# A change to a kernel

A Trainium2 kernel in raw Bass. Each change is traced through the code before it is run; then its result is given, and at the end why.

## The inputs

From the reference program:

~~~python
D_MODEL = 1024
BATCH = 1
SEQ = 1024
DEPTH = 1
DEC_BATCH = 1
DEC_SEQ = 32
PAST_LEN = 2048
CHUNK = 64
N_META = 16
D_LRU = 512
LRU_BLOCKS = 8
LRU_BLOCK = D_LRU // LRU_BLOCKS
CONV_W = 4
LRU_C = 8.0
MLSTM_HEADS = 4
MLSTM_HEAD_DIM = 128
D_MLSTM = MLSTM_HEADS * MLSTM_HEAD_DIM
D_MIX = D_LRU + D_MLSTM
D_IN = 2 * D_LRU + 4 * D_MLSTM + 2 * MLSTM_HEADS
PEER_HEADS = 8
PEER_KEYS = 128
PEER_EXPERTS = PEER_KEYS * PEER_KEYS
PEER_QDIM = 256
PEER_HALF = PEER_QDIM // 2
PEER_TOPK = 16
PEER_BLOCK = 128
EPS = 1e-6
kernel_name = 'hymba_rglru_mlstm_peer_stream_step'
~~~

The reference program's inputs, by name, type and shape:

~~~text
x_prompt: float32 [1, 1024, 1024]
x_sample: float32 [1, 32, 1024]
state_conv: float32 [1, 1, 3, 512]
state_lru: float32 [1, 1, 512]
state_mlstm_c: float32 [1, 1, 4, 128, 128]
state_mlstm_n: float32 [1, 1, 4, 128]
state_mlstm_m: float32 [1, 1, 4]
meta_tokens: float32 [16, 1024]
w_in: float32 [1, 1024, 3080]
b_gates: float32 [1, 8]
conv_w: float32 [1, 4, 512]
conv_b: float32 [1, 512]
lru_wa: float32 [1, 8, 64, 64]
lru_ba: float32 [1, 512]
lru_wx: float32 [1, 8, 64, 64]
lru_bx: float32 [1, 512]
lru_lambda: float32 [1, 512]
mlstm_norm: float32 [1, 512]
w_out: float32 [1, 1024, 1024]
norm_mix: float32 [1, 1024]
norm_ffn: float32 [1, 1024]
peer_wq: float32 [1, 1024, 2048]
peer_keys1: float32 [1, 128, 128]
peer_keys2: float32 [1, 128, 128]
peer_u: float32 [1, 16384, 1024]
peer_v: float32 [1, 16384, 1024]
norm_final: float32 [1024]
~~~

## The kernel

This version passes the check below. Parts that the changes do not touch are left out, as marked.

~~~python
import numpy as np
import concourse.bass as bass
from concourse import mybir
from contextlib import ExitStack
D_MODEL = 1024
SEQ = 1024
SAMPLE = 32
META = 16
D_LRU = 512
HEADS = 4
HEAD = 128
CONV_W = 4
D_IN = 2 * D_LRU + 4 * HEADS * HEAD + 2 * HEADS
PEER_HEADS = 8
TOPK = 16
P = 128
CM = D_MODEL // P
FT = D_LRU // P
BLOCKS = SEQ // P
EPS = 1e-6
GELU_CUBIC = 0.044715
# ... lines 22 to 28 stand in the diff
VECS = 5 * FT + CM
MASKED = -1.0e30
HEAD_TICKS = TOPK
BLOCK_TICKS = PEER_HEADS * HEAD_TICKS
COPY_LAG = 2
QUERY_TICKS = 7
# ... lines 35 to 40 stand in the diff
T_XL, T_GATES, T_GL, T_Q, T_K, T_V, T_O = 37, 43, 45, 52, 59, 66, 73
T_CONV = 44
T_ROWS = 46
T_GELU = 51
T_LRU = 55
T_CHUNK = 74
# ... lines 47 to 52 stand in the diff
MIXER_LEAD = 3
def spread(ap, axis, n):
    shape = list(ap.shape)
    shape[axis] = n
    return ap.to_broadcast(shape)
def is_count(v, number):
    return isinstance(v, int) and v == number
def program(nc, x_prompt, x_sample, meta, w_in, vecs, conv_w, b_gates, lru_wa, lru_wx, w_out, ffn_row, final_row,
            wq, keys, peer_u, peer_v, conv0, lru0, c0, m0, y_prompt, y_sample, conv_out, lru_out, c_out, m_out):
    fp32, u32 = mybir.dt.float32, mybir.dt.uint32
    ALU, ACT, AX = mybir.AluOpType, mybir.ActivationFunctionType, mybir.AxisListType
    ctx = ExitStack()
    with ctx:
        def sb(name, shape, dt=fp32):
            return ctx.enter_context(nc.sbuf_tensor(name, shape, dt))
        def sem(name):
            return ctx.enter_context(nc.semaphore(name))
        win = sb("win", [P, CM, D_IN])
        wout = sb("wout", [P, CM, D_MODEL])
# ... lines 72 to 92 stand in the diff
        dots = sb("dots", [P, PEER_HEADS * TOPK])
        coef = dots
        gl_a = sb("gl_a", [P, TOPK])
        gl_b = sb("gl_b", [P, TOPK])
        wv = sb("wv", [P, SETS, SAMPLE])
        idxv = sb("idxv", [P, P], u32)
# ... lines 99 to 101 left out
        h = sb("h", [P, D_MODEL])
        xn = sb("xn", [P, D_MODEL])
        xT = sb("xT", [P, CM, P])
        xl = sb("xl", [P, FT, CONV_W - 1 + P])
        G = sb("G", [P, FT, P])
        xc = sb("xc", [P, FT, P])
        qk = sb("qk", [P, 2 * FT, P])
        t34 = sb("t34", [P, 2 * FT, P])
        vt = sb("vt", [P, HEADS, HEAD + 1])
# ... lines 111 to 117 stand in the diff
        stat = sb("stat", [P, 9])
# ... lines 119 to 126 stand in the diff
        sigo = qk[:, 0:FT, :]
        t3, t4 = t34[:, 0:FT, :], t34[:, FT:2 * FT, :]
        t1 = xn[:, 0:512].rearrange("p (f t) -> p f t", f=FT)
        t2 = xn[:, 512:1024].rearrange("p (f t) -> p f t", f=FT)
# ... lines 131 to 137 stand in the diff
        choice = kflat
        temps_s, rows_s = ring[:, QUERY_SLOTS + 1, :], ring[:, QUERY_SLOTS + 2, :]
        xT_s = temps_s[:, 0:CM * SAMPLE].rearrange("p (c t) -> p c t", c=CM)
        qrow_s = temps_s[:, 256:512]
        q2_s = temps_s[:, 512:768].rearrange("p (f t) -> p f t", f=2)
        choice_s = ring[:, QUERY_SLOTS, 0:512]
        rowbuf = {"xl": rows_s[:, 0:512], "k": rows_s[:, 512:1024], "gates": temps_s[:, 768:768 + 2 * HEADS],
                  "gl": ring[:, QUERY_SLOTS, 0:512], "q": ring[:, QUERY_SLOTS, 512:1024]}
        BOTH = SAMPLE + META
        def wq_s(ft):
            return ring[:, ft % QUERY_SLOTS, :].rearrange("p (c t) -> p c t", c=CM)
        acc = ctx.enter_context(nc.psum_tensor("acc", [P, D_MODEL], fp32))
        xcur = ctx.enter_context(nc.psum_tensor("xcur", [P, D_MODEL], fp32))
        bank = [ctx.enter_context(nc.psum_tensor(f"bank{b}", [P, 512], fp32)) for b in range(4)]
        bA, bB, bC, bD = bank
        def by4(b):
            return b[:, :].rearrange("p (f t) -> p f t", f=FT)
        def pair(b):
            return b[:, 0:2 * (HEAD + 1)].rearrange("p (h e) -> p h e", h=2)
        s_small = sem("s_small")
        s_rows_bc = sem("s_rows_bc")
        s_state_in = sem("s_state_in")
        s_win = [sem(f"s_win{g}") for g in range(7)]
# ... lines 161 to 166 stand in the diff
        s_y_out = sem("s_y_out")
        s_state_out = sem("s_state_out")
        s_blocks = sem("s_blocks")
        s_const = sem("s_const")
        s_pool = sem("s_pool")
        s_setup = sem("s_setup")
        s_setup_e, s_setup_l, s_setup_a = sem("s_setup_e"), sem("s_setup_l"), sem("s_setup_a")
        s_reset = sem("s_reset")
        s_xcur = sem("s_xcur")
        s_dot, s_arg, s_gexp, s_coef = sem("s_dot"), sem("s_arg"), sem("s_gexp"), sem("s_coef")
        s_wv, s_vsum, s_acc0 = sem("s_wv"), sem("s_vsum"), sem("s_acc0")
        s_idx_ps, s_idxv, s_coef_ps, s_coefv, s_takes = sem("s_idx_ps"), sem("s_idxv"), sem("s_coef_ps"), sem("s_coefv"), sem("s_takes")
        s_acc_out, s_rstd_y, s_y = sem("s_acc_out"), sem("s_rstd_y"), sem("s_y")
        s_xn, s_xt_ps, s_xt = sem("s_xn"), sem("s_xt_ps"), sem("s_xt")
        s_xl_ps, s_xl, s_xc = sem("s_xl_ps"), sem("s_xl"), sem("s_xc")
        s_gl_ps, s_gl, s_gl_arg, s_gl_exp = sem("s_gl_ps"), sem("s_gl"), sem("s_gl_arg"), sem("s_gl_exp")
        s_ri_ps, s_ri_exp, s_ri1, s_i, s_r, s_a, s_m2, s_mult, s_lru = (sem(f"s_{n}") for n in ("ri_ps", "ri_exp", "ri1", "i", "r", "a", "m2", "mult", "lru"))
        s_q_ps, s_q, s_k_ps, s_k, s_v_ps, s_v = (sem(f"s_{n}") for n in ("q_ps", "q", "k_ps", "k", "v_ps", "v"))
        s_g_ps, s_fneg, s_fabs, s_fln, s_mrow, s_rows = (sem(f"s_{n}") for n in ("g_ps", "fneg", "fabs", "fln", "mrow", "rows"))
        s_dg, s_cols_ps, s_cols, s_bc_ps, s_qd, s_wmask, s_w = (sem(f"s_{n}") for n in ("dg", "cols_ps", "cols", "bc_ps", "qd", "wmask", "w"))
        s_kt_ps, s_kw, s_s_ps, s_p, s_num_ps, s_num, s_c_ps, s_c = (sem(f"s_{n}") for n in ("kt_ps", "kw", "s_ps", "p", "num_ps", "num", "c_ps", "c"))
        s_o_ps, s_o, s_o1, s_so, s_hsq, s_hrs, s_ym, s_ym_ps, s_ymT = (sem(f"s_{n}") for n in ("o_ps", "o", "o1", "so", "hsq", "hrs", "ym", "ym_ps", "ymT"))
        s_out_ps, s_h2, s_rstd2, s_xn2, s_x2_ps, s_x2 = (sem(f"s_{n}") for n in ("out_ps", "h2", "rstd2", "xn2", "x2_ps", "x2"))
        s_qp_ps, s_q2, s_score, s_topk, s_gmax, s_gate, s_sel = (sem(f"s_{n}") for n in ("qp_ps", "q2", "score", "topk", "gmax", "gate", "sel"))
        s_qs_tile, s_qrow, s_qs_ps, s_q2s, s_score_s = (sem(f"s_{n}") for n in ("qs_tile", "qrow", "qs_ps", "q2s", "score_s"))
        s_rows_ps, s_rowbuf = sem("s_rows_ps"), sem("s_rowbuf")
        s_ffn_ps = sem("s_ffn_ps")
        s_pool_turn, s_dve_turn, s_sp_turn = sem("s_pool_turn"), sem("s_dve_turn"), sem("s_sp_turn")
        s_dve, s_act = sem("s_dve"), sem("s_act")
        def streams_before(b):
            return 0 if b is None else b + 1
        def experts_before(b):
            return 0 if b is None else b * P + SAMPLE
        def heads_before(b):
            return 0 if b is None else b * PEER_HEADS + SAMPLE // TOPK
        def n_experts(b):
            return SAMPLE if b is None else P
        def column(b, e):
            return P - SAMPLE + e if b is None else e
# ... lines 206 to 258 left out
        def _(sp):
            w_cols = w_in.rearrange("(c p) n -> p c n", p=P)
            def load_win(g):
                lo, hi = 512 * g, min(512 * g + 512, D_IN)
                sp.dma_start(win[:, :, lo:hi], w_cols[:, :, lo:hi]).then_inc(s_win[g], 16)
            def held():
                sp.sem_inc(s_sp_turn, 1)
            def load_wq(b, tiles):
                for ft in tiles:
                    if ft < 2:
                        sp.wait_ge(s_ym_ps, streams_before(b) + 1)
                    else:
                        sp.wait_ge(s_qp_ps, b * 16 + ft - 1)
                    held()
                    sp.dma_start(wq_buf[ft % 2][:, :, :], wq[ft]).then_inc(s_wq[ft % 2], 16)
            def store_states(stream, v, w):
                sp.wait_ge(s_lru, v + 1)
                sp.dma_start(conv_out[stream], xl[:, :, 0:CONV_W - 1]).then_inc(s_state_out, 16)
                sp.dma_start(lru_out[stream], hst[:, :]).then_inc(s_state_out, 16)
                sp.wait_ge(s_c, v + 1)
                sp.dma_start(c_out[stream], C[:, :, :]).then_inc(s_state_out, 16)
                sp.dma_start(m_out[stream], mst[:, :]).then_inc(s_state_out, 16)
            def store_y(b, dst):
                sp.wait_ge(s_y, streams_before(b) + 1)
                held()
                sp.dma_start(dst, xn[0:n_experts(b), :]).then_inc(s_y_out, 16)
            def load_x(b, block):
                sp.wait_ge(s_xcur, streams_before(b))
                held()
                sp.wait_ge(s_y_out, 16 * b)
                held()
                sp.dma_start(xn[:, :], block).then_inc(s_x, 16)
            sp.dma_start(xn[0:SAMPLE, :], x_sample).then_inc(s_x, 16)
            sp.dma_start(xn[SAMPLE:BOTH, :], meta).then_inc(s_x, 16)
            sp.dma_start(vec[:, :], vecs).then_inc(s_small, 16)
            sp.dma_start(cw[:, :, :], conv_w).then_inc(s_small, 16)
            sp.dma_start(bg[:, :], b_gates).then_inc(s_small, 16)
            sp.dma_start(keysT[:, :, :], keys).then_inc(s_small, 16)
            load_win(0)
            sp.dma_start(xl[:, :, 0:CONV_W - 1], conv0).then_inc(s_state_in, 16)
            sp.dma_start(hst[:, :], lru0).then_inc(s_state_in, 16)
            sp.dma_start(C[:, :, :], c0).then_inc(s_state_in, 16)
            sp.dma_start(mst[:, :], m0).then_inc(s_state_in, 16)
            for half in range(2):
                lo = half * 64
                sp.dma_start(wa[lo:lo + 64, :, :], lru_wa[half]).then_inc(s_blocks, 16)
# ... lines 305 to 330 stand in the diff
            sp.wait_ge(s_y_out, 16 * (BLOCKS + 1))
        @block.gpsimd
        def _(pool):
            pool.memset(ident[:, :], 0.0).then_inc(s_pool, 1)
            pool.memset(mask[:, :], 0.0).then_inc(s_pool, 1)
            pool.memset(rep[:, :], 0.0).then_inc(s_pool, 1)
            pool.memset(ones4[:, :], 1.0).then_inc(s_const, 1)
# ... lines 338 to 342 left out
            pool.affine_select(out=ident[:, :], in_=ident[:, :], compare_op=ALU.not_equal, fill=1.0, base=0,
# ... lines 344 to 346 left out
            for q in range(COPIES):
                pool.affine_select(out=rep[:, :], in_=rep[:, :], compare_op=ALU.not_equal, fill=1.0,
                                   base=-SAMPLE * q, pattern=[[-1, SAMPLE]], channel_multiplier=1).then_inc(s_pool, 1)
                pool.wait_ge(s_pool, 4 + q)
            U, V = 0, 1
            def gathers(order, held):
# ... lines 353 to 355 left out
                for which, b, e in order:
                    if which == U and e % TOPK == 0:
                        pool.wait_ge(s_sel, heads_before(b) + e // TOPK + 1)
                    if which == V and b is not None and e % TOPK == 0:
# ... lines 360 to 365 left out
                    if b is None and which == U and e == QUERY_SLOTS:
                        pool.wait_ge(s_sel, SAMPLE // TOPK)
# ... lines 368 to 388 left out
        def _(pe):
            def mm(out, lhsT, rhs, start=True, stop=True):
                return nc.tensor.matmul(out, lhsT, rhs, start=start, stop=stop)
# ... lines 392 to 399 left out
            def project_part(v, n, b, lo, part, name):
# ... lines 401 to 404 left out
                if part == FT - 1:
                    pe.wait_ge(s_rowbuf, rows_count(name))
                    mine = tokens_of(v, n)
# ... lines 408 to 410 left out
            def mixer(v, w, n, full, tick, b=None):
                if tick == T_XT:
# ... lines 413 to 417 left out
                    if looped(v):
                        pe.wait_ge(s_q2, (w - 1) * 16)
# ... lines 420 to 444 left out
                if tick == T_GATES + 1:
                    if n == P:
                        last = project(bB[0:HEADS, P:P + n], D_IN - HEADS, HEADS, n)
                    else:
                        pe.wait_ge(s_rowbuf, rows_count("gates"))
                        mine = tokens_of(v, n)
# ... lines 451 to 508 left out
                if tick == T_V + 1:
# ... lines 510 to 517 left out
                    mm(bD[:, 16:20], spread(ones4[:, :], 1, P), dg4[:, :]).then_inc(s_cols_ps, 1)
# ... lines 519 to 540 left out
                if full and tick == T_CHUNK + 7:
                    pe.wait_ge(s_qd, w + 1)
                    pe.wait_ge(s_p, w + 1)
                    for f in range(HEADS):
                        out = pair(bank[f // 2])[0:n, f % 2, :]
                        mm(out, t3[0:n, f, 0:n], vt[0:n, f, :], stop=False)
                        last = mm(out, t2[:, f, 0:n], C[:, f, :], start=False)
                    last.then_inc(s_num_ps, 1)
                if tick == T_CHUNK + 10:
                    if b is not None:
# ... lines 551 to 557 left out
                    for f in range(HEADS):
                        last = mm(pair(bank[2 + f // 2])[:, f % 2, :], kw[tokens_of(v, n), f, :], vt[tokens_of(v, n), f, :])
# ... lines 560 to 562 left out
                if tick == T_OUT - 2:
                    pe.wait_ge(s_ym, w + 1)
                    pe.wait_ge(s_c, v + 1)
                    for f in range(HEADS):
                        last = nc.tensor.transpose(by4(bC)[:, f, 0:n], t1[0:n, f, :], ident[0:n, 0:n])
                    last.then_inc(s_ym_ps, 1)
                if tick - T_OUT in OUT_PARTS:
# ... lines 570 to 576 left out
                    for half in range(2):
                        last = mm(bank[half][0:n, :], y, wout[:, c, 512 * half:512 * half + 512], start=c == 0, stop=c == CM - 1)
                    if c == CM - 1:
                        last.then_inc(s_out_ps, 1)
                if tick == T_NORM2 - 1:
                    if is_count(v, 0):
                        pe.wait_ge(s_rows_bc, 32)
                    pe.wait_ge(s_ymT, w + 1)
                    pe.wait_ge(s_c, v + 1)
# ... lines 586 to 592 stand in the diff
                    for c in range(CM):
                        last = nc.tensor.transpose(by4(bank[2 + c // 4])[:, c % 4, 0:n], xn[0:n, c * P:(c + 1) * P], ident[0:n, 0:n])
                    last.then_inc(s_x2_ps, 1)
            def query(b, head, step):
                half, part = divmod(step, 2)
                if not 0 <= step < 4:
                    return
                ft = 2 * head + half
# ... lines 601 to 613 stand in the diff
                    last.then_inc(s_qp_ps, 1)
                else:
                    if half == 0 and head >= 1:
                        pe.wait_ge(s_topk, heads_before(b) + head)
                    pe.wait_ge(s_q2, b * 16 + ft + 1)
                    mm(bA[:, P * half:P * half + P], q2[:, half, :], keysT[:, half, :]).then_inc(s_score, 1)
            def query_sample(tick):
                ft = tick - T_SAMPLE_Q
                if 0 <= ft < 2 * PEER_HEADS:
                    if ft == 0:
                        pe.wait_ge(s_x2, 1)
                    pe.wait_ge(s_wq_s[ft % QUERY_SLOTS], ft // QUERY_SLOTS * 16 + 16)
                    group, at = divmod(ft, 2 * COPIES)
                    q, half = divmod(at, 2)
                    out = acc[SAMPLE * q:SAMPLE * q + SAMPLE, 512 * group + P * half:512 * group + P * half + P]
                    for c in range(CM):
                        last = mm(out, xT_s[:, c, :], wq_s(ft)[:, c, :], start=c == 0, stop=c == CM - 1)
                    last.then_inc(s_qs_tile, 1)
                for group in range(2):
                    if tick == T_SAMPLE_Q + 8 * group + 9:
                        pe.wait_ge(s_qrow, group + 1)
                        for half in range(2):
                            last = nc.tensor.transpose(acc[:, 512 * group + 256 + P * half:512 * group + 256 + P * half + P],
                                                       qrow_s[:, P * half:P * half + P], ident[:, :])
                        last.then_inc(s_qs_ps, 1)
                    if tick == T_SAMPLE_Q + 8 * group + 11:
                        pe.wait_ge(s_q2s, group + 1)
# ... lines 641 to 646 stand in the diff
                pe.wait_ge(s_topk, 2)
                for half in range(2):
                    last = mm(acc[0:n, 512 * half:512 * half + 512], ident[0:n, 0:n], h[0:n, 512 * half:512 * half + 512], stop=False)
                last.then_inc(s_acc0, 1)
            def add_residual(b, tick):
# ... lines 652 to 654 left out
                if g == 0:
                    pe.wait_ge(s_h2, streams_before(b) + 1)
                for half in range(2):
                    lo = SAMPLE * ((g + GROUPS // 2 * half) % GROUPS)
                    last = mm(acc[lo:lo + SAMPLE, 512 * half:512 * half + 512], ident[:, SAMPLE * g:SAMPLE * g + SAMPLE],
# ... lines 660 to 662 left out
            def spread_rows(out, values, done):
                for g in range(GROUPS):
                    last = mm(spread_of(out)[:, g, :], takes[:, g, :], values)
                last.then_inc(done, 1)
            def spread_choice(b, head):
                if is_count(b, 0) and head == 0:
# ... lines 669 to 673 left out
                else:
                    copied = (b - 1) * PEER_HEADS + (min(at, 0) + BLOCK_TICKS - 2) // TOPK
# ... lines 676 to 678 left out
            def spread_coef(b, g, tick, more):
                pe.wait_ge(s_coef, heads_before(b) + g + 1)
                if spread_bank(tick) is bB:
                    at = TOPK * g + TOPK + 1
                    seen = sum(1 for head in range(PEER_HEADS) if spread_tick(head) <= at)
                    if b < BLOCKS - 1:
                        seen += sum(1 for head in range(PEER_HEADS) if spread_tick(head) + BLOCK_TICKS <= at)
# ... lines 686 to 696 left out
            def expert_sum(b, j):
# ... lines 698 to 701 left out
                final = j == n - 1 if b is None else j >= n - GROUPS
                opens = b is not None and j < GROUPS
                if b is not None and j == 0:
                    pe.wait_ge(s_acc_out, streams_before(b))
                for half in range(2):
                    lo = 0 if b is None else SAMPLE * ((j + GROUPS // 2 * half) % GROUPS)
                    last = mm(acc[lo:lo + SAMPLE, 512 * half:512 * half + 512], wv[:, j % SETS, :],
                              ring[:, slot, 512 * half:512 * half + 512], start=opens, stop=final)
                last.then_inc(s_vsum, 1)
            def beside(b, tick, more):
                for head in range(PEER_HEADS):
                    query(b, head, tick + BLOCK_TICKS - query_start(head))
# ... lines 714 to 717 left out
                if more:
                    mixer(b + 3, b + 2, P, True, tick, b)
                    for head in range(PEER_HEADS):
                        query(b + 1, head, tick - query_start(head))
                        if tick - BLOCK_TICKS == spread_tick(head):
                            spread_choice(b + 1, head)
            for tick in range(T_MIXER, BLOCK_TICKS):
                mixer(0, 0, SAMPLE, True, tick)
            for tick in range(T_MIXER, BLOCK_TICKS):
# ... lines 727 to 729 left out
            for step in range(LAG + MIXER_LEAD):
                if MIXER_LEAD <= step < SAMPLE - LAG + MIXER_LEAD:
                    expert_sum(None, step - MIXER_LEAD)
                for t in range(T_MIXER + MIXER_PACE * step, T_MIXER + MIXER_PACE * (step + 1)):
                    mixer(2, 1, P, True, t)
                    for head in range(PEER_HEADS):
                        if t < BLOCK_TICKS:
                            query(0, head, t - query_start(head))
                        if t < BLOCK_TICKS and t - BLOCK_TICKS == spread_tick(head):
                            spread_choice(0, head)
            for tick in range(LAG):
                expert_sum(None, SAMPLE - LAG + tick)
# ... lines 742 to 747 stand in the diff
                for tick in range(LAG):
                    expert_sum(b, P - LAG + tick)
                    if tick == 1:
                        spread_coef(b, PEER_HEADS - 1, tick, False)
# ... lines 752 to 760 stand in the diff
                    spread_coef(b, PEER_HEADS - 1, tick, False)
        @block.scalar
        def _(act):
            count = [0]
            def link(ins):
                count[0] += 1
                ins.then_inc(s_act, 1)
                act.wait_ge(s_act, count[0])
# ... lines 769 to 773 left out
            def rstd(n, col, width):
                link(a(stat[0:n, col + 1:col + 2], stat[0:n, col:col + 1], ACT.Ln, scale=1.0 / width, bias=eps[0:n, :]))
                return a(stat[0:n, col + 2:col + 3], stat[0:n, col + 1:col + 2], ACT.Exp, scale=-0.5)
# ... lines 777 to 782 left out
            def mixer(v, w, n, full, tick):
                m = BOTH if is_count(v, 0) else n
                if is_count(v, 0):
                    if tick == T_XL:
                        rows_out(bA, 512, "xl")
                    if tick == T_GATES:
                        rows_out(bB, 2 * HEADS, "gates")
# ... lines 790 to 795 left out
                if full and tick == T_NORM:
                    act.wait_ge(s_x, 32 if is_count(v, 0) else 16 * v + 16)
# ... lines 798 to 803 left out
                    a(xn[0:m, :], xn[0:m, :], ACT.Copy, scale=stat[0:m, 2:3]).then_inc(s_xn, 1)
# ... lines 805 to 810 left out
                if tick == T_XL + 5:
# ... lines 812 to 816 left out
                    a(xl[:, :, CONV_W - 1:CONV_W - 1 + n], by4(bA)[:, :, 0:n], ACT.Copy).then_inc(s_xl, 1)
                if tick == T_ROWS - 1:
# ... lines 819 to 822 left out
                    a(rows[0][:, 0:n], bB[0:HEADS, P:P + n], ACT.Identity, scale=-1.0, bias=nbf[:, :]).then_inc(s_fneg, 1)
# ... lines 824 to 827 left out
                if full and tick == T_GELU:
                    act.wait_ge(s_gl_ps, w + 1)
                    a(G[:, :, 0:n], by4(bC)[:, :, 0:n], ACT.Copy)
                    a(t3[:, :, 0:n], by4(bC)[:, :, 0:n], ACT.Square).then_inc(s_gl, 1)
# ... lines 832 to 835 left out
                if tick == T_ROWS + 3:
# ... lines 837 to 839 left out
                    a(rows[4][:, 0:n], rows[4][:, 0:n], ACT.Exp, scale=-1.0, bias=mst[:, :]).then_inc(s_rows, 1)
                if full and tick == T_Q + 6:
                    act.wait_ge(s_q_ps, w + 1)
                    a(qT[:, :, 0:n], by4(bD)[:, :, 0:n], ACT.Copy).then_inc(s_q, 1)
                if tick == T_K + 7:
                    act.wait_ge(s_k_ps, v + 1)
                    a(kT[:, :, 0:n], by4(bC)[:, :, 0:n], ACT.Copy, scale=float(HEAD) ** -0.5).then_inc(s_k, 1)
# ... lines 847 to 862 left out
                if full and tick == T_V + 6:
                    act.wait_ge(s_v_ps, projected(v))
                    a(vt[0:m, :, 0:HEAD], by4(bB)[0:m, :, :], ACT.Copy).then_inc(s_v, 1)
# ... lines 866 to 879 left out
                if full and tick == T_CHUNK + 6:
# ... lines 881 to 883 left out
                    a(sigo[0:n, :, :], by4(bD)[0:n, :, :], ACT.Exp, scale=-1.0).then_inc(s_o, 1)
# ... lines 885 to 896 left out
                if full and tick == T_NORM2 + 1:
                    act.wait_ge(s_h2, w + 1)
                    link(a(xn[0:n, :], h[0:n, :], ACT.Square, accum_out=stat[0:n, 3:4]))
                    rstd(n, 3, D_MODEL).then_inc(s_rstd2, 1)
                if full and tick == T_NORM2 + 4:
# ... lines 902 to 904 left out
                    a(to[:, 4:8, 0:n], by4(bD)[:, :, 0:n], ACT.Copy).then_inc(s_x2, 1)
# ... lines 906 to 909 left out
            def query(b, head, step):
                half = (step - 1) // 2
                if step in (1, 3):
                    ft = 2 * head + half
                    act.wait_ge(s_qp_ps, b * 16 + ft + 1)
                    if ft >= 2:
                        act.wait_ge(s_score, b * 16 + ft - 1)
                    a(q2[:, half, :], bank[2 + half][:, 0:P], ACT.Copy).then_inc(s_q2, 1)
# ... lines 918 to 930 left out
            def take_over(b):
                act.wait_ge(s_xn2, streams_before(b) + 1)
                act.wait_ge(s_x2, streams_before(b) + 1)
# ... lines 934 to 948 left out
            def spread_coef(b, g, tick):
                act.wait_ge(s_coef_ps, b * PEER_HEADS + g + 1)
                act.wait_ge(s_wv, experts_before(b))
                for q in range(COPIES):
                    mine = slice(SAMPLE * q, SAMPLE * q + SAMPLE)
# ... lines 954 to 956 left out
            def weights(b, j):
# ... lines 958 to 965 left out
                if b is not None or j >= SETS:
                    act.wait_ge(s_vsum, experts_before(b) + j - SETS + 1)
                a(wv[:, j % SETS, :], rep[:, :], ACT.Copy, scale=at).then_inc(s_wv, 1)
# ... lines 969 to 979 left out
            def square_sums(b):
# ... lines 981 to 983 left out
                act.wait_ge(s_acc_out, streams_before(b) + 1)
# ... lines 985 to 987 left out
                rstd(n, 6, D_MODEL).then_inc(s_rstd_y, 1)
# ... lines 989 to 1006 left out
            a(sp_t[:, 1, :], sp_t[:, 1, :], ACT.Exp, scale=-1.0).then_inc(s_setup_e, 1)
            act.wait_ge(s_setup_e, 1)
            a(sp_t[:, 2, :], sp_t[:, 1, :], ACT.Ln, bias=1.0).then_inc(s_setup_l, 1)
# ... lines 1010 to 1031 left out
            for tick in range(LAG):
                weights(None, SAMPLE - LAG + tick)
# ... lines 1034 to 1038 left out
            for b in range(BLOCKS - 1):
                for tick in range(LAG, BLOCK_TICKS):
# ... lines 1041 to 1057 left out
            b = BLOCKS - 1
            for tick in range(LAG, BLOCK_TICKS):
# ... lines 1060 to 1062 left out
                finish(b, tick)
                beside(b, tick, False)
            for tick in range(LAG):
                if tick == 0:
                    gelu_exp(b, PEER_HEADS - 1)
                weights(b, P - LAG + tick)
                if tick == 1:
                    spread_coef(b, PEER_HEADS - 1, tick)
            take_sums(b)
            square_sums(b)
        @block.vector
        def _(dve):
            count = [0]
            def link(ins):
                count[0] += 1
                ins.then_inc(s_dve, 1)
                dve.wait_ge(s_dve, count[0])
                return ins
# ... lines 1081 to 1085 left out
            tt, ts, stt = dve.tensor_tensor, dve.tensor_scalar, dve.scalar_tensor_tensor
            def setup():
                dve.wait_ge(s_small, 64)
                link(ts(sp_t[:, 0, :], vec[:, lam], -1.0, None, ALU.mult))
                stt(sp_t[:, 1, :], sp_t[:, 0, :], -1.0, sp_t[:, 0, :], ALU.mult, ALU.max).then_inc(s_setup_a, 1)
                ts(neg[:, :], vec[:, 0:2 * FT], -1.0, None, ALU.mult)
                ts(nbf[:, :], bg[:, 1:2], -1.0, None, ALU.mult)
                dve.wait_ge(s_setup_l, 1)
                e, ln, z, z2, p = (sp_t[:, k, :] for k in (1, 2, 3, 4, 5))
                link(ts(z, e, 2.0, None, ALU.add))
                link(dve.reciprocal(z, z))
                link(tt(z, z, e, ALU.mult))
                link(tt(z2, z, z, ALU.mult))
                link(ts(p, z2, 1.0 / 7, 1.0 / 5, ALU.mult, ALU.add))
                link(tt(p, p, z2, ALU.mult))
                link(ts(p, p, 1.0 / 3, None, ALU.add))
                link(tt(p, p, z2, ALU.mult))
                link(ts(p, p, 1.0, 2.0, ALU.add, ALU.mult))
                link(tt(p, p, z, ALU.mult))
                link(ts(z2.bitcast(u32), e, 0.2, None, ALU.is_lt))
                link(dve.copy_predicated(ln, z2.bitcast(u32), p))
                link(stt(ln, sp_t[:, 0, :], 0.0, ln, ALU.max, ALU.add))
                ts(decay_c[:, 0:FT], ln, -8.0, None, ALU.mult)
                ts(decay_c[:, FT:2 * FT], ln, 16.0, None, ALU.mult).then_inc(s_setup, 1)
# ... lines 1110 to 1115 left out
            def choose(scores, temp, hh, chosen, step):
                less, sums = temp[:, 0:TOPK * TOPK], temp[:, TOPK * TOPK:2 * TOPK * TOPK]
                square = [P, 2, TOPK, TOPK]
                hits = temp.rearrange("p (w k j) -> p w k j", w=2, k=TOPK)
                mine = slice(TOPK * hh, TOPK * hh + TOPK)
                if step == 0:
                    top16(scores[0], less[:, 0:P], tops[:, 0, :], topi[:, 0, :])
                if step == 1:
# ... lines 1124 to 1130 stand in the diff
                    link(dve.max(best[:, 0:8], sums))
                    link(dve.match_replace(less, best[:, 0:8], sums, -3.0e38))
                    link(dve.max(best[:, 8:16], less))
                if step == 3:
# ... lines 1135 to 1144 stand in the diff
                    link(dve.tensor_reduce(eh[:, :, :], hits, AX.X, ALU.add))
                    link(stt(ef[:, :], eh[:, 0, :], float(P), eh[:, 1, :], ALU.mult, ALU.add))
                    dve.tensor_copy(idx[:, mine], ef[:, :]).then_inc(s_sel, 1)
            def query(b, head, step):
                step -= 4
# ... lines 1150 to 1154 left out
                if step == 5:
                    if head >= PEER_HEADS - SAMPLE // TOPK:
                        dve.wait_ge(s_vsum, SAMPLE)
                pair_of = [bA[:, P * half:P * half + P] for half in range(2)]
                choose(pair_of, choice, head, heads_before(b) + head + 1, step)
            def spread_choice(b, head):
                dve.wait_ge(s_idx_ps, b * PEER_HEADS + head + 1)
                for q in range(COPIES):
                    mine = slice(SAMPLE * q, SAMPLE * q + SAMPLE)
                    last = dve.tensor_copy(idxv[mine, TOPK * head:TOPK * head + TOPK].rearrange("p (g k) -> p g k", g=GROUPS),
                                           spread_of(bB)[mine, :, GROUPS * q:GROUPS * q + GROUPS])
# ... lines 1166 to 1174 left out
            def mixer(v, w, n, full, tick):
# ... lines 1176 to 1193 left out
                if tick == T_ROWS:
                    dve.wait_ge(s_fneg, v + 1)
                    stt(rows[1][:, 0:n], rows[0][:, 0:n], -1.0, rows[0][:, 0:n], ALU.mult, ALU.max).then_inc(s_fabs, 1)
                if tick == T_ROWS + 2:
# ... lines 1198 to 1203 left out
                    tt(rows[0][:, 0:n], rows[2][:, 0:n], rows[4][:, 0:n], ALU.add).then_inc(s_mrow, 1)
                if full and tick == T_GELU + 1:
# ... lines 1206 to 1208 left out
                    ts(t3[:, :, 0:n], t3[:, :, 0:n], -26.0, None, ALU.max).then_inc(s_gl_arg, 1)
# ... lines 1210 to 1212 left out
                if tick == T_ROWS + 4:
                    dve.wait_ge(s_rows, v + 1)
                    link(dve.tensor_copy(mst[:, :], rows[0][:, n - 1:n]))
                    ts(dg4[:, :], ident[0:HEADS, 0:HEADS], rows[4][:, n - 1:n], None, ALU.mult).then_inc(s_dg, 1)
                if tick == T_LRU + 2:
                    dve.wait_ge(s_ri_exp, v + 1)
                    ts(t1[:, :, 0:n], t1[:, :, 0:n], 2.0 ** 60, 1.0, ALU.min, ALU.add)
                    ts(t2[:, :, 0:n], t2[:, :, 0:n], 2.0 ** 60, 1.0, ALU.min, ALU.add).then_inc(s_ri1, 1)
# ... lines 1221 to 1236 left out
                if tick == T_LRU + 11:
                    link(dve.copy_predicated(t1[:, :, 0:n], t4[:, :, 0:n].bitcast(u32), by4(bA)[:, :, 0:n]))
                    ts(t1[:, :, 0:n], t1[:, :, 0:n], 2.0 ** -60, None, ALU.max).then_inc(s_m2, 1)
# ... lines 1240 to 1252 left out
                if tick == T_V + 7:
                    dve.wait_ge(s_kt_ps, v + 1)
                    dve.wait_ge(s_cols, v + 1)
                    mine = tokens_of(v, n)
                    tt(kw[mine, :, :], by4(bC)[mine, :, :], spread(cols[mine, 2, :].unsqueeze(2), 2, HEAD), ALU.mult).then_inc(s_kw, 1)
                if full and tick == T_CHUNK + 1:
                    dve.wait_ge(s_bc_ps, w + 1)
                    tt(t3[0:n, :, 0:n], by4(bA)[0:n, :, 0:n], spread(mask[0:n, 0:n].unsqueeze(1), 1, HEADS), ALU.add).then_inc(s_wmask, 1)
                    dve.wait_ge(s_q, w + 1)
                    tt(t2[:, :, 0:n], by4(bB)[:, :, 0:n], qT[:, :, 0:n], ALU.mult).then_inc(s_qd, 1)
                if full and tick == T_CHUNK + 5:
                    dve.wait_ge(s_w, w + 1)
                    dve.wait_ge(s_s_ps, w + 1)
                    tt(t3[0:n, :, 0:n], t3[0:n, :, 0:n], by4(bC)[0:n, :, 0:n], ALU.mult).then_inc(s_p, 1)
                if full and tick == T_CHUNK + 8:
                    dve.wait_ge(s_o, w + 1)
                    ts(sigo[0:n, :, :], sigo[0:n, :, :], 2.0 ** 60, 1.0, ALU.min, ALU.add).then_inc(s_o1, 1)
# ... lines 1270 to 1294 left out
                if tick == T_CHUNK + 14:
                    link(tt(t1[0:n, :, :], t1[0:n, :, :], sigo[0:n, :, :], ALU.mult))
                    dve.wait_ge(s_hrs, w + 1)
                    tt(t1[0:n, :, :], t1[0:n, :, :], spread(hstat[0:n, :].unsqueeze(2), 2, HEAD), ALU.mult).then_inc(s_ym, 1)
                if tick == T_NORM2:
                    dve.wait_ge(s_out_ps, w + 1)
                    dve.wait_ge(s_xn, projected(v))
                    for half in range(2):
                        last = tt(h[0:n, 512 * half:512 * half + 512], bank[half][0:n, :], h[0:n, 512 * half:512 * half + 512], ALU.add)
                    last.then_inc(s_h2, 1)
                if tick == T_NORM2 + 2:
                    dve.wait_ge(s_ffn_ps, w + 1)
                    dve.wait_ge(s_rstd2, w + 1)
                    for half in range(2):
                        last = stt(xn[0:n, 512 * half:512 * half + 512], h[0:n, 512 * half:512 * half + 512], stat[0:n, 5:6],
                                   bank[2 + half][0:n, :], ALU.mult, ALU.mult)
                    last.then_inc(s_xn2, 1)
            def dot(b, e):
                slot, arrived = row_of(0, b, e)
                if e == 0:
                    dve.wait_ge(s_xcur, streams_before(b) + 1)
                dve.wait_ge(s_row[slot], arrived)
                row = ring[:, slot, :]
                stt(row, row, 1.0, xcur[:, :], ALU.mult, ALU.mult, accum_out=dots[:, column(b, e):column(b, e) + 1]).then_inc(s_dot, 1)
            def gelu_arg(b, g):
# ... lines 1320 to 1322 left out
                link(tt(gl_a[:, :], d, d, ALU.mult))
                link(stt(gl_a[:, :], gl_a[:, :], 1.0 / GELU_CUBIC, d, ALU.add, ALU.mult))
                ts(gl_a[:, :], gl_a[:, :], -25.5 / GELU_CUBIC, None, ALU.max).then_inc(s_arg, 1)
                dve.wait_ge(s_gate, heads_before(b) + g + 1)
                link(tt(gl_b[:, :], d, gate[:, first:first + TOPK], ALU.mult))
            def coefficients(b, g):
                dve.wait_ge(s_gexp, heads_before(b) + g + 1)
                tt(coef[:, column(b, TOPK * g):column(b, TOPK * g) + TOPK], gl_a[:, :], gl_b[:, :], ALU.mult).then_inc(s_coef, 1)
            def dots_of(b, e):
                dot(b, e)
                if e % TOPK == TOPK - 1:
# ... lines 1334 to 1342 stand in the diff
                    if tick == spread_tick(head) + COPY_LAG:
                        spread_choice(b, head)
                if more:
                    mixer(b + 3, b + 2, P, True, tick)
                    for head in range(PEER_HEADS):
                        query(b + 1, head, tick - query_start(head))
                        if tick - BLOCK_TICKS == spread_tick(head) + COPY_LAG:
# ... lines 1350 to 1352 left out
            for tick in range(T_MIXER, BLOCK_TICKS):
                mixer(0, 0, SAMPLE, True, tick)
# ... lines 1355 to 1358 left out
            dve.memset(mst[:, :], 0.0).then_inc(s_reset, 1)
            dve.wait_ge(s_reset, 1)
            for tick in range(T_MIXER, BLOCK_TICKS):
# ... lines 1362 to 1365 left out
            for step in range(LAG + MIXER_LEAD):
                if step == MIXER_LEAD:
                    coefficients(None, 0)
                if MIXER_LEAD <= step < SAMPLE - LAG + MIXER_LEAD:
                    dots_of(None, LAG + step - MIXER_LEAD)
                for t in range(T_MIXER + MIXER_PACE * step, T_MIXER + MIXER_PACE * (step + 1)):
                    mixer(2, 1, P, True, t)
                    for head in range(PEER_HEADS):
                        if t < BLOCK_TICKS:
                            query(0, head, t - query_start(head))
                        if t < BLOCK_TICKS and t - BLOCK_TICKS == spread_tick(head) + COPY_LAG:
# ... lines 1377 to 1379 left out
                if tick == TOPK:
                    coefficients(0, 0)
                if tick == 0:
                    coefficients(None, 1)
                beside(0, tick, False)
# ... lines 1385 to 1391 stand in the diff
                        coefficients(b, tick // TOPK - 1)
                    beside(b, tick, True)
                for tick in range(LAG):
                    if tick == 0:
                        coefficients(b, PEER_HEADS - 1)
                    dots_of(b + 1, tick)
                    if tick == TOPK:
                        coefficients(b + 1, 0)
                    beside(b + 1, tick, False)
# ... lines 1401 to 1407 stand in the diff
                    coefficients(b, tick // TOPK - 1)
                beside(b, tick, False)
            coefficients(b, PEER_HEADS - 1)
            finish(b)
def kernel(**inputs):
# ... lines 1413 to 1421 left out
    ins = {
# ... lines 1423 to 1428 left out
        "b_gates": a["b_gates"][0].reshape(2, HEADS).T,
# ... lines 1430 to 1432 left out
        "ffn_row": a["norm_ffn"],
        "final_row": a["norm_final"][None],
        "wq": a["peer_wq"][0].reshape(CM, P, 2 * PEER_HEADS, P).transpose(2, 1, 0, 3),
# ... lines 1436 to 1444 left out
    outs = {
        "y_prompt": (SEQ, D_MODEL),
# ... lines 1447 to 1466 left out
~~~

## The check

Each version is built for the chip and then run in the instruction-level simulator with its race detector on. The run must end, and the outputs must be finite and agree with the reference within bounds. A version can fail by a data race, a semaphore race, a deadlock, NaN or inf, wrong values, a read of memory that it has not written, or a refusal by the build. The simulator fills memory that was never written with NaN and refuses most reads of bytes that still belong to an earlier tile. The race detector takes semaphore waits and drains, with what follows from them, as order. Queue order serves between TensorE's matmuls and transposes, except in the row-tile case below; on another engine it does not order a compute instruction's write after an earlier compute instruction's read, whatever the distance. It also counts as data races, when nothing orders them, two engines on one PSUM bank and 32-partition quadrant, reads included; two matmuls from different row tiles of one tiling mode into one bank and quadrant; and two Pool instructions in which different Q7 cores both read or both write the same 16 partitions, the cores being counted from each operand's start partition. A wait on an engine's compute instruction covers its earlier compute instructions. Most reads of SBUF or PSUM bytes last written under another tensor's name are refused, padding included.

## Change 1, to the kernel above

~~~diff
--- before.py
+++ after.py
@@ -22,7 +22,9 @@
 GELU_SCALE = -2.0 * (2.0 / np.pi) ** 0.5
 COPIES = P // SAMPLE
 RING = 10
-SETS = 4
+SETS = 8
+KEPT = 2
+MOVED = 2 * PEER_HEADS - KEPT
 LAG = TOPK + 2
 GROUPS = P // SAMPLE
 QUERY_SLOTS = 5
@@ -35,6 +37,7 @@
 T_PICK = 10
 T_NORM, T_XT, T_XT_OUT = 30, 35, 36
 T_RESIDUAL = LAG + GROUPS
+T_FINAL = LAG + 3
 PARTS = (0, 2, 4, 5)
 WIDE_PARTS = (0, 2, 3, 5)
 OUT_PARTS = WIDE_PARTS + tuple(7 + t for t in WIDE_PARTS)
@@ -47,6 +50,7 @@
 T_OUT = 91
 T_NORM2 = 105
 T_QUERY0 = 110
+FINAL_HEAD = -(-(T_FINAL + 1 + BLOCK_TICKS - T_QUERY0) // QUERY_TICKS)
 T_MIXER = T_NORM
 T_SAMPLE_Q = 30
 MIXER_PACE = 5
@@ -72,21 +76,19 @@
         wa = sb("wa", [P, FT, P // 2])
         wx = sb("wx", [P, FT, P // 2])
         keysT = sb("keysT", [P, 2, P])
-        ffn = sb("ffn", [CM, P])
-        final_bc = sb("final_bc", [P, D_MODEL])
+        norms = sb("norms", [SAMPLE + CM, P])
+        ffn, final = norms[0:CM, :], norms[SAMPLE:SAMPLE + CM, :]
         vec = sb("vec", [P, VECS])
         cw = sb("cw", [P, FT, CONV_W])
-        bg = sb("bg", [HEADS, 2])
+        of_heads = sb("of_heads", [HEADS, 5])
+        bg, nbf, ones4, mst = (of_heads[:, lo:hi] for lo, hi in ((0, 2), (2, 3), (3, 4), (4, 5)))
         ident = sb("ident", [P, P])
         mask = sb("mask", [P, P])
         rep = sb("rep", [P, SAMPLE])
         iota = sb("iota", [P, TOPK])
-        ones4 = sb("ones4", [HEADS, 1])
         eps = sb("eps", [P, 1])
         neg = sb("neg", [P, 2 * FT])
-        nbf = sb("nbf", [HEADS, 1])
         decay_c = sb("decay_c", [P, 2 * FT])
-        sp_t = sb("sp_t", [P, 6, FT])
         ring = sb("ring", [P, RING, D_MODEL])
         idx = sb("idx", [P, PEER_HEADS * TOPK], u32)
         gate = sb("gate", [P, PEER_HEADS * TOPK])
@@ -111,7 +113,6 @@
         kw = sb("kw", [P, HEADS, HEAD])
         C = sb("C", [P, HEADS, HEAD + 1])
         hst = sb("hst", [P, FT])
-        mst = sb("mst", [HEADS, 1])
         dg4 = sb("dg4", [HEADS, HEADS])
         cols = sb("cols", [P, 5, HEADS])
         den = sb("den", [P, HEADS])
@@ -119,8 +120,9 @@
         hstat = sb("hstat", [P, HEADS])
         tops = sb("tops", [P, 2, TOPK])
         topi = sb("topi", [P, 2, TOPK], u32)
-        ci = sb("ci", [P, 3, TOPK], u32)
-        eh = sb("eh", [P, 2, TOPK])
+        ci = sb("ci", [P, 2, TOPK], u32)
+        eh = tops
+        sp_t = tops[:, :, :].rearrange("p w k -> p (w k)")[:, 0:6 * FT].rearrange("p (k f) -> p k f", k=6)
         gmax = sb("gmax", [P, PEER_HEADS])
         gsum = sb("gsum", [P, PEER_HEADS])
         qT, kT = qk[:, 0:FT, :], qk[:, FT:2 * FT, :]
@@ -131,7 +133,7 @@
         ba, bx, lam, mnorm, convb = (slice(FT * a, FT * a + FT) for a in range(5))
         nmix = slice(5 * FT, 5 * FT + CM)
         wq_buf = [qk, t34]
-        wq_kept = sb("wq_kept", [P, CM, P])
+        wq_kept = sb("wq_kept", [P, KEPT, CM, P])
         q2 = G
         kflat = kw[:, :, :].rearrange("p h d -> p (h d)")
         rows = [kflat[0:HEADS, P * r:P * r + P] for r in range(4)] + [xl[0:HEADS, f, CONV_W - 1:CONV_W - 1 + P] for f in range(2)]
@@ -161,6 +163,7 @@
         s_wout = sem("s_wout")
         s_x = sem("s_x")
         s_wq_kept = sem("s_wq_kept")
+        s_final_ps = sem("s_final_ps")
         s_wq = [sem("s_wq0"), sem("s_wq1")]
         s_wq_s = [sem(f"s_wq_s{r}") for r in range(QUERY_SLOTS)]
         s_row = [sem(f"s_row{r}") for r in range(RING)]
@@ -305,26 +308,25 @@
                 sp.dma_start(wx[lo:lo + 64, :, :], lru_wx[half]).then_inc(s_blocks, 16)
             for g in (6, 1, 2, 3, 4, 5):
                 load_win(g)
-            sp.dma_start(ffn[:, :], ffn_row.rearrange("o (c n) -> (o c) n", c=CM)).then_inc(s_rows_bc, 16)
-            sp.dma_start(final_bc[:, :], spread(final_row, 0, P)).then_inc(s_rows_bc, 16)
+            sp.dma_start(ffn, ffn_row.rearrange("o (c n) -> (o c) n", c=CM)).then_inc(s_rows_bc, 16)
+            sp.dma_start(final, final_row.rearrange("o (c n) -> (o c) n", c=CM)).then_inc(s_rows_bc, 16)
             sp.dma_start(wout[:, :, :], w_out.rearrange("(c p) n -> p c n", p=P)).then_inc(s_wout, 16)
             for ft in range(QUERY_SLOTS):
                 sp.dma_start(wq_s(ft), wq[ft]).then_inc(s_wq_s[ft], 16)
-            sp.dma_start(wq_kept[:, :, :], wq[2 * PEER_HEADS - 1]).then_inc(s_wq_kept, 16)
+            for k in range(KEPT):
+                sp.dma_start(wq_kept[:, k, :, :], wq[MOVED + k]).then_inc(s_wq_kept, 16)
             store_states(0, 0, 0)
             for ft in range(QUERY_SLOTS, 2 * PEER_HEADS):
                 sp.wait_ge(s_qs_tile, ft - QUERY_SLOTS + 1)
                 sp.dma_start(wq_s(ft), wq[ft]).then_inc(s_wq_s[ft % QUERY_SLOTS], 16)
             sp.wait_ge(s_lru, 2)
             sp.dma_start(xn[:, :], x_prompt[0:P, :]).then_inc(s_x, 16)
-            load_wq(0, range(14))
+            load_wq(0, range(MOVED))
             store_y(None, y_sample)
             for b in range(BLOCKS - 1):
                 load_x(b + 1, x_prompt[b * P + P:b * P + 2 * P, :])
-                load_wq(b, range(14, 15))
-                load_wq(b + 1, range(14))
+                load_wq(b + 1, range(MOVED))
                 store_y(b, y_prompt[b * P:b * P + P, :])
-            load_wq(BLOCKS - 1, range(14, 15))
             store_states(1, BLOCKS + 1, BLOCKS)
             store_y(BLOCKS - 1, y_prompt[(BLOCKS - 1) * P:BLOCKS * P, :])
             sp.wait_ge(s_state_out, 128)
@@ -586,7 +588,7 @@
                     if b is not None:
                         pe.wait_ge(s_coefv, b * PEER_HEADS + 6)
                     for c in range(CM):
-                        last = mm(by4(bank[2 + c // 4])[:, c % 4, :], spread(ident[0:CM, c:c + 1], 1, P), ffn[:, :])
+                        last = mm(by4(bank[2 + c // 4])[:, c % 4, :], spread(ident[0:CM, c:c + 1], 1, P), ffn)
                     last.then_inc(s_ffn_ps, 1)
                 if tick == T_NORM2 + 3:
                     pe.wait_ge(s_xn2, w + 1)
@@ -601,13 +603,15 @@
                 if part == 0:
                     if ft == 0:
                         pe.wait_ge(s_x2, streams_before(b) + 1)
+                    if ft == 2 * FINAL_HEAD:
+                        pe.wait_ge(s_y, b + 1)
                     if ft >= 2:
                         pe.wait_ge(s_q2, b * 16 + ft - 1)
-                    if ft == 2 * PEER_HEADS - 1:
-                        pe.wait_ge(s_wq_kept, 16)
-                        tile = wq_kept
+                    if ft >= MOVED:
+                        pe.wait_ge(s_wq_kept, 16 * KEPT)
+                        tile = wq_kept[:, ft - MOVED, :, :]
                     else:
-                        pe.wait_ge(s_wq[half], b * 16 * (PEER_HEADS - half) + 16 * head + 16)
+                        pe.wait_ge(s_wq[half], 16 * (b * len(range(half, MOVED, 2)) + head + 1))
                         tile = wq_buf[half]
                     for c in range(CM):
                         last = mm(bank[2 + half][:, 0:P], tile[:, c, :], xT[:, c, :], start=c == 0, stop=c == CM - 1)
@@ -641,6 +645,15 @@
                         for half in range(2):
                             last = mm(acc[:, 512 * group + P * half:512 * group + P * half + P], q2_s[:, half, :], keysT[:, half, :])
                         last.then_inc(s_score_s, 1)
+            def spread_final(b):
+                if is_count(b, BLOCKS - 1):
+                    pe.wait_ge(s_q2, b * 16 + 16)
+                else:
+                    after = 0 if b is None else b + 1
+                    pe.wait_ge(s_q2, after * 16 + 2 * FINAL_HEAD)
+                for c in range(CM):
+                    last = mm(by4(bank[2 + c // 4])[:, c % 4, :], spread(ident[SAMPLE:SAMPLE + CM, SAMPLE + c:SAMPLE + c + 1], 1, P), final)
+                last.then_inc(s_final_ps, 1)
             def take_up(b):
                 n = n_experts(b)
                 pe.wait_ge(s_h2, streams_before(b) + 1)
@@ -742,6 +755,8 @@
                 beside(0, tick, False)
             for b in range(BLOCKS - 1):
                 for tick in range(LAG, BLOCK_TICKS):
+                    if tick == T_FINAL:
+                        spread_final(b - 1 if b else None)
                     expert_sum(b, tick - LAG)
                     add_residual(b, tick)
                     beside(b, tick, True)
@@ -752,9 +767,12 @@
                     beside(b + 1, tick, False)
             b = BLOCKS - 1
             for tick in range(LAG, BLOCK_TICKS):
+                if tick == T_FINAL:
+                    spread_final(b - 1)
                 expert_sum(b, tick - LAG)
                 add_residual(b, tick)
                 beside(b, tick, False)
+            spread_final(b)
             for tick in range(LAG):
                 expert_sum(b, P - LAG + tick)
                 if tick == 1:
@@ -1124,7 +1142,7 @@
                     top16(scores[1], less[:, P:2 * P], tops[:, 1, :], topi[:, 1, :])
                     tt(sums.rearrange("p (a b) -> p a b", a=TOPK), spread(tops[:, 0, :].unsqueeze(2), 2, TOPK),
                        spread(tops[:, 1, :].unsqueeze(1), 1, TOPK), ALU.add).then_inc(s_topk, 1)
-                best, among = gate[:, mine], ci[:, 0, :]
+                best, among = gate[:, mine], tops[:, 0, :].bitcast(u32)
                 if step == 2:
                     dve.wait_ge(s_topk, chosen)
                     held()
@@ -1135,10 +1153,10 @@
                     dve.max_index(among[:, 0:8], best[:, 0:8], sums)
                     link(dve.max_index(among[:, 8:16], best[:, 8:16], less))
                     ts(gmax[:, hh:hh + 1], best[:, 0:1], -1.0, None, ALU.mult).then_inc(s_gmax, 1)
-                    ts(ci[:, 1, :], among, 4, None, ALU.logical_shift_right)
-                    link(ts(ci[:, 2, :], among, TOPK - 1, None, ALU.bitwise_and))
+                    ts(ci[:, 0, :], among, 4, None, ALU.logical_shift_right)
+                    link(ts(ci[:, 1, :], among, TOPK - 1, None, ALU.bitwise_and))
                 if step == 4:
-                    link(tt(hits, ci[:, 1:3, :].unsqueeze(3).to_broadcast(square),
+                    link(tt(hits, ci[:, :, :].unsqueeze(3).to_broadcast(square),
                             iota[:, :].unsqueeze(1).unsqueeze(1).to_broadcast(square), ALU.is_equal))
                     link(tt(hits, hits, topi[:, :, :].unsqueeze(2).to_broadcast(square), ALU.mult))
                 if step == 5:
@@ -1334,9 +1352,12 @@
                     gelu_arg(b, e // TOPK)
             def finish(b):
                 n = n_experts(b)
+                dve.wait_ge(s_final_ps, streams_before(b) + 1)
                 dve.wait_ge(s_rstd_y, streams_before(b) + 1)
-                y = xn[0:n, :]
-                stt(y, y, stat[0:n, 8:9], final_bc[0:n, :], ALU.mult, ALU.mult).then_inc(s_y, 1)
+                for half in range(2):
+                    y = xn[0:n, 512 * half:512 * half + 512]
+                    last = stt(y, y, stat[0:n, 8:9], bank[2 + half][0:n, :], ALU.mult, ALU.mult)
+                last.then_inc(s_y, 1)
             def beside(b, tick, more):
                 for head in range(PEER_HEADS):
                     query(b, head, tick + BLOCK_TICKS - query_start(head))
@@ -1385,7 +1406,7 @@
             for b in range(BLOCKS - 1):
                 restart()
                 for tick in range(LAG, BLOCK_TICKS):
-                    if tick == LAG + 3:
+                    if tick == T_FINAL:
                         finish(b - 1 if b else None)
                     dots_of(b, tick)
                     if tick % TOPK == 0:
@@ -1401,7 +1422,7 @@
             restart()
             b = BLOCKS - 1
             for tick in range(LAG, BLOCK_TICKS):
-                if tick == LAG + 3:
+                if tick == T_FINAL:
                     finish(b - 1)
                 dots_of(b, tick)
                 if tick % TOPK == 0:
~~~

### Trace

1. Hunks in order.
- SETS goes 4 to 8. KEPT=2 and MOVED=14 are new.
- T_FINAL = 18+3 = 21. FINAL_HEAD = ceil((21+1+128-110)/7) = ceil(40/7) = 6.
- `norms` [40,128] replaces `ffn` and `final_bc`. `of_heads` [4,5] holds bg, nbf, ones4 and mst. `sp_t` and `eh` become views of `tops`, and `ci` drops to two planes.
- `wq_kept` holds two tiles. `s_final_ps` is new.
- SP: two row loads into `norms`, two kept tiles, and moved tiles 0..13 only.
- PE: ffn operand, query waits, `spread_final` writing bC and bD, and its three call sites.
- DVE: `among` lies in tops; ci planes are renumbered; `finish` reads bank[2] and bank[3].

2. SETS. `wv` is [P,8,32]. At b=0, j=0, ACT waits s_vsum >= 32-8+1 = 25, which is sample expert 24 in slot 24%8 = 0. At b=1, j=5: 160+5-7 = 158, expert 125 of block 0, slot 5. At j=127 slot 7 waits for j=119. 32 and 128 both divide by 8, so reuse stays exact across streams.

3. Space. Growth is 4096 (wq_kept) + 512 (wv). Savings are 4096 (final_bc), 96 (sp_t), 64 (ci) and 128 (eh). Net is +224 bytes, less if small tensors are padded.
The printed tensors after the change are:
- win 98560, wout 32768, wa+wx+keysT 3072, norms 512, small constants about 1480: 136392.
- ring 40960, idx/gate/dots 1536, gl 128, wv 1024, idxv 512: 180552.
- h, xn, xT 12288; xl 2096; G, xc 4096; qk, t34 8192; vt 2064; kw 2048; C 2064: 213400.
- small statistics about 650 and wq_kept 8192: about 222240.

The three left-out lines probably hold takes and coefv, about 2560. The sum already exceeds 208 KiB (212992) and did so before the change, so that reserve is not in force for the passing kernel. Against 229376 some 4 KiB remain. The exact total cannot be formed; a small risk stays.

4. `norms`. ffn is on partitions 0..7, final on 32..39. lhsT is ident[32:40, 32+c] spread to 128 columns, and rhs starts at 32 too. ident[32+k, 32+c] is 1 only for k=c, so every output partition receives row c of final. Columns c*128 land at bank 2+c//4, block c%4, matching halves of 512. Both loads add 16 to s_rows_bc, and PE waits for 32 at mixer 0 before any spread_final.

5. `of_heads`. bg is written by DMA (columns 0..1), nbf by DVE (2), ones4 by a Pool memset (3), mst by DMA and DVE (4). The bytes are disjoint. `spread(ones4[:, :], 1, P)` still gives [4,128]. All readers start at partition 0.

6. Could `sp_t` collide with `tops`? 6*4 = 24 floats fit in 32. The setup chain ends with reads of ln for decay_c. The first top16 comes later, in the sample choice. DVE queue order alone would not cover that write after read, but many `link` waits on s_dve intervene, each covering earlier DVE work. ACT's read of plane 1 precedes its s_setup_l increment, for which DVE waits.

7. `among` in tops. Step 1's add reads tops and increments s_topk; step 2 waits `s_topk, chosen` before step 3 writes `among`. The second max_index is linked, covering the first. Both ci writes read `among`, and `link(ts(ci[:, 1, :]...))` covers both reads. Step 5's reduce then writes eh over it, linked before stt reads it, and stt is linked before the idx copy. The next head starts 7 ticks later, while the six choose steps span 6 ticks, so lifetimes do not overlap. Sample groups are 8 ticks apart; their choose call is left out.

8. wq counts. len(range(0,14,2)) = len(range(1,14,2)) = 7. Block 0, head 0 waits 16; head 6 waits 112; block 1, head 0 waits 128. Block 7, head 6 waits 16*(49+7) = 896, all the increments. Tile ft waits s_qp_ps b*16+ft-1, so ft-2 has finished with that buffer and its DMA was consumed; no two DMAs on one semaphore overlap. Tiles 14 and 15 wait for 32 on s_wq_kept, the full count of both DMAs. The removed tile-14 load took only its own s_qp_ps wait; the next tile 0 still waits s_ym_ps.

9. First trip of `spread_final(None)`, b=0, tick 21. It waits s_q2 >= 12. Head 5 starts at 145-128 = 17; its steps are at ticks 17..20, and ACT's twelfth copy is at tick 20. Thus all ACT reads of bC and bD precede the writes. Head 6 starts at 152-128 = 24, and `ft == 12` waits s_y >= 1, which finish(None) supplies after reading both banks. Middle trip b=3: s_q2 >= 3*16+12 and s_final_ps becomes 4; finish(2) waits 3+1 = 4; PE ft 12 waits s_y 4, also finish(2). Last: calls number 7+1+1 = 9, and finish(7) waits 9.

10. Is there a cycle? DVE at tick 21 waits PE tick 21, which waits ACT tick 20, which needs PE tick 19. PE's s_topk wait for head 5 needs head 4's step 1, DVE tick 10+5 = 15. PE tick 24 needs DVE tick 21. SP tile 13 needs s_qp_ps 12, issued at PE tick 19, before the s_y wait. finish also needs s_rstd_y from ACT; the tick of square_sums is left out. It must come before ACT's tick 25 copy of ft 12, and the earlier schedule already served a finish at tick 21. No cycle appears.

11. Row tiles. The final matmuls have K=8 at row 32; ffn and ones4 matmuls use row 0 and the same banks. The order is not left to the queue: s_q2 before covers earlier PE work through s_qp_ps, and s_y at ft 12 covers the final matmuls before mixer tick 35. The last spread_final follows PE's s_y >= 8 wait.

12. Last call after tick 127. Could ACT still be reading a coefficient spread in bC or bD? spread_bank is left out. PE has by then issued expert 109, whose weight comes after ACT's copy of group 6; the wait for s_wv before that matmul is not printed. Group 7 is spread at tick 1, a time when queries normally occupy bC and bD, so bB is the likely bank, though the definition is not shown.

13. `finish` operands: one SBUF input, one PSUM input, a pointer scalar on quadrant 0, fp32 output in SBUF. The Trainium skill's PSUM page allows VectorE at most one PSUM tensor input, and this has one. The s_y increment sits on the second half and covers the first.

14. Weighing. No printed fault was found. The riskiest new access is DVE's read of bC and bD in finish; `pe.wait_ge(s_y, b + 1)` at ft 12 and the s_q2 wait in spread_final close it. Remaining doubt lies in the space total, the bank choice and ACT's tick for square_sums. The forecast is a pass.

Verdict before the run: it passes the check (chance of passing: 77 in 100).

### Result

The version failed with a data race.

~~~text
RaceCondition: Single-core race (core 0)
WRITE(xn) without proper synchronization with prior op READ(xn) that updates s_y_out to 128, but this WRITE only waited on s_y_out >= 112. The prior op is SDMA packets on HWDGE queue of SP (qSPDynamicHW) engines 0,1,2,3,4,5,6,7,8,9,10,11,12,13,14,15 (#173 on engine 0).
Prior Instruction I-507 :  SP DMACopy out=[dt.float32@y_prompt_set+786432:[[1024, 128], [1, 1024]]] in=[dt.float32@xn_set:[[1024, 128], [1, 1024]]] queue=qSPDynamicHW mode=Copy oob_is_err=True cce_op=AluOpType.bypass single_packet=False ant_dge_precooked=True  update:S[s_y_out]+=16
Current Instruction I-25585 : ACT Activation wait:S[s_vsum]>=1056 out=[dt.float32@xn_set:[[1024, 128], [1, 512]]] in=[dt.float32@acc_set:[[1024, 128], [1, 512]], 0, 1, 0] func=ActivationFunctionType.Copy 
~~~

## Trying a fix

The current instruction is ACT's copy of `acc` into `xn`; its s_vsum >= 1056 is 7*128+32+128, so it is `take_sums` of block 7. The prior one, I-507, reads `xn` at offset 786432 = 6*128*1024: `store_y` of block 6, the eighth store, taking s_y_out to 128. The known 112 is `load_x(7)`'s wait, 16*7. The change deleted `load_wq(BLOCKS - 1, range(14, 15))`, issued behind that store. A later packet's write follows an earlier packet's read in one ring, so PE's wait for tile 14 carried the order onward to s_vsum. Tile 15 never did. Earlier blocks keep it through the next `load_x`; block 7 has none. ACT must wait for 128 before `take_sums(b)`, which also orders `finish` through s_rstd_y.

~~~diff
--- before.py
+++ after.py
@@ -1087,4 +1087,5 @@
                 if tick == 1:
                     spread_coef(b, PEER_HEADS - 1, tick)
+            act.wait_ge(s_y_out, 16 * BLOCKS)
             take_sums(b)
             square_sums(b)
~~~

16 * 8 = 128 counts the sample's store and those of blocks 0 to 6. The ninth store waits s_y >= 9, which follows ACT's s_rstd_y, so its increment is ordered after the new wait. The eighth store needs only `finish(6)` at tick 21 and the tile loads before it, so no cycle forms. The remaining risk is a fault in what follows: `finish(7)`, its banks and the final values. It weighs little. Chance of passing: 88 in 100.

The patched version passed the check.

The run confirms that the added wait closes the race and brings no deadlock; it was not run on a chip. The patch cures the fault: block 6's store has completed before the last `take_sums` writes `xn`. The body of `take_sums` is left out; that it holds the reported copy is read from the message's `s_vsum` count, and the patch, placed in front of the call, bears it out. The try puts the offset 786432 on `xn`; in the message it belongs to `y_prompt`, the destination, and `xn` is read from its start. The forecast's "needs only `finish(6)` at tick 21 and the tile loads before it" is too narrow: SP also passes the `s_xcur` and `s_y_out` waits of `load_x(7)` first. No other printed place needs the same wait.

## Why change 1 failed

The settled rule has two halves. Within one ring a later packet's write comes after an earlier packet's read, and nothing is ordered across engines; so a wait for the full count of a load queued behind a store can show that the store has finished reading. Without such a load, or another later DMA that writes behind the store's reads in every ring that it uses and whose full count is waited for, the store's own full count is needed before a compute instruction overwrites the buffer, as the Trainium skill's DMA page has it. Before the change, PE's wait on `s_wq[0]` for tile 14 gave that cover.

On a chip nothing orders the write either, so a late store could send wrong values to `y_prompt`; nearly a block of work lies between, and harm was not run.

The trace in hindsight. Step 8 fell short: "The removed tile-14 load took only its own s_qp_ps wait". It looked at the wait in front of the load and not at what waiting for the load's completion proved about DMAs queued before it. No step traced `xn` from `sp.dma_start(dst, xn[0:n_experts(b), :]).then_inc(s_y_out, 16)` to its next writer in the last block.

The printed SP order showed it. After the change, `store_y(b, ...)` for b = 6 is followed only by `store_states(1, BLOCKS + 1, BLOCKS)`, whose DMAs raise `s_state_out`, for which the printed code waits only on SP, and then by the last `store_y`. The calls `take_sums(b)` and `square_sums(b)` stand at the end of the ACT program, and the DVE's `finish(b)` rewrites `xn` in place, so block 7's result had to enter `xn` before it. The patched version puts its wait in front of those two calls.

Step 14 ranked the new reads of bC and bD as the riskiest place, while the exposed access was an old one left without cover. The wq counts of step 8 and the `s_q2` and `s_final_ps` numbers of step 9 hold.

To carry over. When a change removes a DMA, list the earlier transfers on its queue that a wait on its completion also covered. Check in every iteration, the last included, that each buffer they read is still covered before its next writer. The cover may be a full-count wait on the transfer itself, or on a later DMA that writes behind its reads in every ring that it uses.
